# A change to a kernel

A Trainium2 kernel in raw Bass. Each change is traced through the code before it is run; then its result is given, and at the end why.

## The inputs

From the reference program:

~~~python
D_MODEL = 1024
BATCH = 1
SEQ = 1024
DEPTH = 1
HEAD_DIM = 64
SWA_Q_HEADS = 8
SWA_KV_HEADS = 2
SWA_GROUP = SWA_Q_HEADS // SWA_KV_HEADS
WINDOW = 128
SWA_BLOCK = 128
DIFF_HEADS = 4
DIFF_QBLOCK = 128
ROPE_THETA = 10000.0
N_EXPERTS = 32
TOP_K = 4
D_FF = D_MODEL
SWIGLU_LIMIT = 7.0
SWIGLU_ALPHA = 1.702
MOE_BLOCK = 128
RMS_EPS = 1e-5
SWA_Q_W = SWA_Q_HEADS * HEAD_DIM
SWA_KV_W = SWA_KV_HEADS * HEAD_DIM
DIFF_QK_W = DIFF_HEADS * 2 * HEAD_DIM
DIFF_V_W = DIFF_HEADS * 2 * HEAD_DIM
IN_SPLITS = (SWA_Q_W, SWA_KV_W, SWA_KV_W, DIFF_QK_W, DIFF_QK_W, DIFF_V_W, D_MODEL, D_MODEL)
IN_WIDTH = sum(IN_SPLITS)
kernel_name = "hybrid_swa_sink_diffattn_gated_moe"
_drawn_inputs = setup_inputs
def setup_inputs(seed: int = 0) -> dict:
    key = jax.random.key(seed)
    ks = jax.random.split(key, 22)
    n = lambda k, shape, s: jax.random.normal(k, shape, jnp.float32) * s
    L, D, E, F = DEPTH, D_MODEL, N_EXPERTS, D_FF
    return {
        "x": n(ks[0], (BATCH, SEQ, D), 1.0),
        "attn_norm_g": 1.0 + n(ks[1], (L, D), 0.01),
        "w_in": n(ks[2], (L, D, IN_WIDTH), D ** -0.5),
        "b_in": n(ks[3], (L, IN_WIDTH), 0.02),
        "swa_sinks": n(ks[4], (L, SWA_Q_HEADS), 0.5),
        "diff_lambda_q1": n(ks[5], (L, HEAD_DIM), 0.1),
        "diff_lambda_k1": n(ks[6], (L, HEAD_DIM), 0.1),
        "diff_lambda_q2": n(ks[7], (L, HEAD_DIM), 0.1),
        "diff_lambda_k2": n(ks[8], (L, HEAD_DIM), 0.1),
        "diff_subln_g": 1.0 + n(ks[9], (L, 2 * HEAD_DIM), 0.01),
        "w_swa_out": n(ks[10], (L, SWA_Q_W, D), SWA_Q_W ** -0.5),
        "w_diff_out": n(ks[11], (L, DIFF_V_W, D), DIFF_V_W ** -0.5),
        "w_o": n(ks[12], (L, D, D), D ** -0.5),
        "ffn_norm_g": 1.0 + n(ks[13], (L, D), 0.01),
        "router_w": n(ks[14], (L, D, E), D ** -0.5),
        "router_b": n(ks[15], (L, E), 0.01),
        "w1": n(ks[16], (L, E, D, 2 * F), D ** -0.5),
        "b1": n(ks[17], (L, E, 2 * F), 0.01),
        "w2": n(ks[18], (L, E, F, D), F ** -0.5),
        "b2": n(ks[19], (L, E, D), 0.01),
        "final_norm_g": 1.0 + n(ks[20], (D,), 0.01),
    }
def setup_inputs(seed=0):
    import zlib
    import numpy as np
    out = dict(_drawn_inputs(seed))
    spreads = {}
    factors = {'swa_sinks': 7.391,
     'diff_lambda_q1': 29.08,
     'diff_subln_g': 7.894,
     'b1': 8.0,
     'b2': 46.537,
     'final_norm_g': 200.0,
     'ffn_norm_g': 2.922,
     'router_b': 8.872}
    for name, (base, spread) in spreads.items():
        noise = np.random.default_rng([zlib.crc32(name.encode()), seed]).standard_normal(out[name].shape)
        drawn = base * np.exp(spread * noise) if base else spread * noise
        out[name] = __import__('jax').numpy.asarray(drawn.astype(out[name].dtype))
    for name, factor in factors.items():
        out[name] = (out[name] * factor).astype(out[name].dtype)
    return out
~~~

## The kernel

This version passes the check below. Parts that the changes do not touch are left out, as marked.

~~~python
import numpy as np
from contextlib import ExitStack
import concourse.bass as bass
from concourse import mybir
F32 = mybir.dt.float32
BF16 = mybir.dt.bfloat16
I32 = mybir.dt.int32
U32 = mybir.dt.uint32
ALU = mybir.AluOpType
ACT = mybir.ActivationFunctionType
AX = mybir.AxisListType
P = 128
D = 1024
S = 1024
NT = S // P
KD = D // P
HD = 64
SWA_HEADS, SWA_KV = 8, 2
DIFF_HEADS = 4
NEXP, TOPK = 32, 4
FF = 1024
EPS = 1e-5
ATT_SCALE = HD ** -0.5
LAM_INIT = 0.8 - 0.6
NEG = -1.0e30
C_QA, C_KA, C_VA, C_QB, C_KB, C_VB, C_GA, C_GB, C_END = 0, 512, 640, 768, 1280, 1792, 2304, 3328, 4352
NCAT = C_GA
CHUNKS = [(C_QA, 512), (C_KA, 256), (C_QB, 512), (C_KB, 512), (C_VB, 512)]
TURNED_CHUNKS = 4
# ... lines 30 to 36 stand in the diff
    causal = np.where(k <= q, 0.0, NEG).astype(np.float32)
    before = np.where(k > q, 0.0, NEG).astype(np.float32)
    pos = np.arange(S, dtype=np.float32)
    inv = np.float32(10000.0) ** (-np.arange(0, HD, 2, dtype=np.float32) / np.float32(HD))
    ang = (pos[:, None] * inv[None, :].astype(np.float32)).astype(np.float32)
    c, s = np.cos(ang).astype(np.float32), np.sin(ang).astype(np.float32)
    cos = np.concatenate([c, c], 1).reshape(NT, P, HD).transpose(1, 0, 2).reshape(P, NT * HD)
    sin = np.concatenate([-s, s], 1).reshape(NT, P, HD).transpose(1, 0, 2).reshape(P, NT * HD)
    return np.ascontiguousarray(np.concatenate([ident, before, causal], 1)), np.ascontiguousarray(np.concatenate([cos, sin], 1))
def units_before(kind, u):
    return sum(1 for x in UNITS[:u] if x[0] == kind)
def exps_before(u):
    return 2 * u + units_before("swa", u)
def low_turns(u):
    return u + units_before("swa", u)
def high_turns(u):
    return sum((2 if i else 0) if kind == "swa" else (1 if i > 3 else 0) for kind, i, _ in UNITS[:u])
SLABS = [(d, 0) for d in range(AHEAD)] + [(d, 1) for d in range(AHEAD)] + [(d, br) for d in range(AHEAD, KD) for br in range(2)]
SLOT_OF = [(n + 2, 1) if n < 2 else (n, 2) if n < 4 else (n % 4, n // 4 + 2 * (n % 4 // 2)) for n in range(len(SLABS))]
def gates_of(m):
    return [1] if m // 2 < AHEAD else [0, 1]
def gates_before(m, br):
    return sum(len(gates_of(x)) for x in range(m)) + gates_of(m).index(br)
def keys_of(unit):
    kind, i, _ = unit
    if kind == "diff":
        return list(range(i + 1))
    return [i - 1, i] if i else [0]
def program(nc, a):
    with ExitStack() as kept:
        tabs_s = kept.enter_context(nc.sbuf_tensor("tabs_s", [P, 3 * P], F32))
        reg_h = kept.enter_context(nc.sbuf_tensor("reg_h", [P, 8192], F32))
        reg_r = kept.enter_context(nc.sbuf_tensor("reg_r", [P, 3 * 8192], F32))
# ... lines 70 to 72 left out
def attention_half(nc, a, tabs_s, reg_h, reg_r, x_back):
# ... lines 74 to 77 left out
    with ctx:
        def sb(name, shape, dt=F32):
            return ctx.enter_context(nc.sbuf_tensor(name, shape, dt))
        def sem(name):
            return ctx.enter_context(nc.semaphore(name))
        pair = [ctx.enter_context(nc.psum_tensor(f"pair{i}", [P, 1024], F32)) for i in range(2)]
        bank = [pair[i // 2][:, 512 * (i % 2):512 * (i % 2 + 1)] for i in range(4)]
        bank += [ctx.enter_context(nc.psum_tensor(f"bank{i}", [P, 512], F32))[:, :] for i in range(4, 8)]
        ident, causal, band = tabs_s[:, 0:P], tabs_s[:, 2 * P:3 * P], tabs_s[:, P:3 * P]
# ... lines 87 to 98 left out
        lamv = sb("lamv", [P, 4 * HD])
        early = sb("early", [P, D + NCAT + 2 * NT * HD])
        g1_b = early[:, 0:D]
        bias_b = early[:, D:D + NCAT]
        cos_s = early[:, D + NCAT:D + NCAT + NT * HD].rearrange("p (t d) -> p t d", t=NT)
        sin_s = early[:, D + NCAT + NT * HD:].rearrange("p (t d) -> p t d", t=NT)
        reg_qa = sb("reg_qa", [P, 4096])
        reg_qb = sb("reg_qb", [P, 4096])
        reg_ka = sb("reg_ka", [P, 2048])
        reg_p = reg_r[:, 0:8192]
        reg_w = reg_r[:, 8192:16384]
        reg_kv = reg_r[:, 16384:]
        reg_g = sb("reg_g", [P, 2048])
        hT = reg_h[:, :].rearrange("p (k n) -> p k n", k=KD)
        x2 = reg_h[:, :].rearrange("p (t n) -> p t n", t=NT)
        qaT = reg_qa[:, :].rearrange("p (j n) -> p j n", j=4)
        qbT = reg_qb[:, :].rearrange("p (j n) -> p j n", j=4)
        kaT = reg_ka[:, 0:1024]
        va = reg_ka[:, 1024:2048].rearrange("p (t e) -> p t e", t=NT)
        kbT = reg_kv[:, 0:4096].rearrange("p (j n) -> p j n", j=4)
        vb = reg_kv[:, 4096:8192].rearrange("p (t e) -> p t e", t=NT)
        wo_s = reg_kv.rearrange("p (k n) -> p k n", k=KD)
        wch = [reg_w[:, i * 4096:(i + 1) * 4096] for i in range(2)]
        obn = reg_w[:, 4096:8192].rearrange("p (t j e) -> p t j e", t=NT, j=4)
        mixT = reg_w.rearrange("p (k n) -> p k n", k=KD)
        xin = [reg_p[:, i * 1024:(i + 1) * 1024] for i in range(2)]
        hn = [reg_p[:, 2048 + i * 1024:2048 + (i + 1) * 1024] for i in range(2)]
        junk = reg_p[:, 4096:5120]
        biased = [reg_p[:, 5120 + i * 512:5120 + (i + 1) * 512] for i in range(2)]
        roped = [reg_p[:, 6144 + i * 512:6144 + (i + 1) * 512] for i in range(2)]
        rot = [reg_p[:, 7168 + i * 512:7168 + (i + 1) * 512] for i in range(2)]
        probs = [[reg_p[:, (2 * b + c) * 1024:(2 * b + c + 1) * 1024] for c in range(2)] for b in range(2)]
        pT = [reg_p[:, 4096 + b * 1024:4096 + (b + 1) * 1024] for b in range(2)]
        junk_o = reg_p[:, 6144:6144 + P]
        w_sd = reg_p.rearrange("p (a j n) -> p a j n", a=2, j=4)
# ... lines 134 to 140 stand in the diff
        rms_ready = sem("rms_ready")
        h_ready = sem("h_ready")
        h_turned = sem("h_turned")
        hT_act, hT_dve = sem("hT_act"), sem("hT_dve")
        w_in_s = [sem("w_in0"), sem("w_in1")]
        proj_done, proj_taken = sem("proj_done"), sem("proj_taken")
# ... lines 147 to 152 stand in the diff
        pv_ready, o_taken = sem("pv_ready"), sem("o_taken")
        fill_done, fill_taken = sem("fill_done"), sem("fill_taken")
        subln_rms, scale_ready = sem("subln_rms"), sem("scale_ready")
        o_turned, obT_ready = sem("o_turned"), sem("obT_ready")
        wsd_in, wo_in = sem("wsd_in"), sem("wo_in")
        gw_in = [sem(f"gw_in{i}") for i in range(4)]
        gate_ready, gate_sig, y_ready, mix_done = sem("gate_ready"), sem("gate_sig"), sem("y_ready"), sem("mix_done")
        def gate_bank(m, br):
            return bank[br + 6 * (m % 2)]
        x_d = a["x"][0].rearrange("(t p) n -> t p n", p=P)
        w_in_d = a["w_in"][0].rearrange("(k p) n -> p k n", p=P)
        N_FIRST, N_ROPE, N_LATE = 2 * 16, 2 * 16, 10 * 16
        NPROJ = len(CHUNKS) * NT
        block = ctx.enter_context(nc.Block())
        @block.sync
        def _(sp):
            sp.dma_start(xin[0], x_d[0]).then_inc(x_in[0], 16)
            sp.dma_start(g1_b, a["attn_norm_g"][0].partition_broadcast(P)).then_inc(first_in, 16)
            sp.dma_start(tabs_s[:, :], tabs_d).then_inc(first_in, 16)
            sp.dma_start(xin[1], x_d[1]).then_inc(x_in[1], 16)
            def load_chunk(c):
                at, n = CHUNKS[c]
                if c >= 2:
                    sp.wait_ge(proj_done, NT * (c - 1))
                sp.dma_start(wch[c % 2][:, 0:8 * n].rearrange("p (k n) -> p k n", k=KD),
                             w_in_d[:, :, at:at + n]).then_inc(w_in_s[c % 2], 16)
            load_chunk(0)
            for t in range(2, NT):
                sp.wait_ge(h_ready, t - 1)
                sp.dma_start(xin[t % 2], x_d[t]).then_inc(x_in[t % 2], 16)
                if t == 3:
                    sp.dma_start(early[:, D + NCAT:], rope_d).then_inc(rope_in, 16)
                    sp.dma_start(bias_b, a["b_in"][0, 0:NCAT].partition_broadcast(P)).then_inc(rope_in, 16)
            load_chunk(1)
            for n, name in enumerate(("diff_lambda_q1", "diff_lambda_k1", "diff_lambda_q2", "diff_lambda_k2")):
                sp.dma_start(lamv[:, n * HD:(n + 1) * HD], a[name][0].partition_broadcast(P)).then_inc(late_in, 16)
# ... lines 189 to 194 left out
                                 a["b_in"][0, C_GA + 512 * n:C_GA + 512 * (n + 1)].rearrange("(k p) -> p k", p=P)).then_inc(late_in, 16)
            for c in range(2, len(CHUNKS)):
                load_chunk(c)
            w_ga_gb = [a["w_in"][0, :, at:at + D].rearrange("(k p) n -> p k n", p=P) for at in (C_GA, C_GB)]
            def load_gate(n):
                d, br = SLABS[n]
                slot, _ = SLOT_OF[n]
                sp.dma_start(ring[slot].rearrange("p (k n) -> p k n", k=KD),
                             w_ga_gb[br][:, :, d * P:(d + 1) * P]).then_inc(gw_in[slot], 16)
            load_gate(0)
            load_gate(1)
            for n in (2, 3):
                sp.wait_ge(fill_done, 2 * (n - 1))
                load_gate(n)
            sp.wait_ge(pv_ready, UNITS.index(("swa", NT - 1, 0)) + 1)
            load_gate(4)
            load_gate(5)
            for n in (6, 7):
                sp.wait_ge(fill_done, 2 * (n - 3))
                load_gate(n)
            w_swa = a["w_swa_out"][0].rearrange("(g j d) n -> g d j n", g=2, j=4)
            sp.wait_ge(pv_ready, NU)
            for g in range(2):
                sp.dma_start(w_sd[64 * g:64 * g + 64, 0, :, :], w_swa[g]).then_inc(wsd_in, 16)
            sp.dma_start(w_sd[:, 1, :, :], a["w_diff_out"][0].rearrange("(j p) n -> p j n", p=P)).then_inc(wsd_in, 16)
            sp.dma_start(wo_s, a["w_o"][0].rearrange("(k p) n -> p k n", p=P)).then_inc(wo_in, 16)
            for n in range(8, len(SLABS)):
                d, br = SLABS[n - 4]
                sp.wait_ge(gate_ready, gates_before(2 * d + 1, br) + 1)
                load_gate(n)
            sp.wait_ge(gate_ready, gates_before(2 * KD - 1, 1) + 1)
            for t in range(NT):
# ... lines 227 to 239 stand in the diff
        @block.scalar
        def _(act):
            def norm_rms(t):
                act.wait_ge(x_in[t % 2], 16 * (t // 2 + 1))
                act.activation(junk, xin[t % 2], ACT.Square, accum_out=ss1[:, t:t + 1])
                act.drain()
                act.activation(rms1[:, t:t + 1], ss1[:, t:t + 1], ACT.Sqrt, bias=eps_c, scale=1.0 / D).then_inc(rms_ready, 1)
            def store_h(t):
                act.wait_ge(h_turned, 2 * t + 1)
                act.activation(hT[:, 0:4, t * P:(t + 1) * P], bank[4 + 2 * (t % 2)][:, :].rearrange("p (k n) -> p k n", k=4),
                               ACT.Copy).then_inc(hT_act, 1)
            act.wait_ge(lam_dot, 1)
            def store_qk(n):
                c, t = divmod(n, NT)
                act.wait_ge(rope_turned, n + 1)
                b = bank[2 + n % 2]
                blk = slice(t * P, (t + 1) * P)
                if c == 1:
                    act.activation(kaT[:, blk], b[:, 0:P], ACT.Copy).then_inc(qk_stored, 1)
                else:
                    dst = {0: qaT, 2: qbT, 3: kbT}[c]
                    act.activation(dst[:, :, blk], b[:, :].rearrange("p (j n) -> p j n", j=4), ACT.Copy).then_inc(qk_stored, 1)
            for t in range(NT + 1):
                if t < NT:
                    norm_rms(t)
                if t >= 1:
                    store_h(t - 1)
                if t >= 3:
                    store_qk(t - 3)
            for n in range(NT - 2, TURNED_CHUNKS * NT):
                store_qk(n)
            act.wait_ge(lam_dot, 3)
            act.activation(lam_e, lam_s, ACT.Exp).then_inc(lam_exp, 1)
            def exps(u):
                kind, i, j = UNITS[u]
                n = len(keys_of(UNITS[u])) * P
                for c in range(2):
                    act.wait_ge(max_ready, 2 * u + c + 1)
                    if c == 0 and u >= 2:
                        act.wait_ge(low_turned, low_turns(u - 1))
                        act.wait_ge(high_turned, high_turns(u - 1))
                    if kind == "swa":
                        for h in range(4):
                            at = 4 * c + h
                            ins = act.activation(probs[u % 2][c][:, h * n:(h + 1) * n], pair[c][:, h * n:(h + 1) * n], ACT.Exp,
                                                 bias=nm8[:, at:at + 1], scale=ATT_SCALE, accum_out=ls8[:, at:at + 1])
                        ins.then_inc(exp_ready, 1)
                    else:
                        s = 2 * (u % 2) + c
                        act.activation(probs[u % 2][c][:, 0:n], pair[c][:, 0:n], ACT.Exp, bias=nm[:, s:s + 1],
                                       scale=ATT_SCALE, accum_out=lsum[:, s:s + 1]).then_inc(exp_ready, 1)
                if kind == "swa":
                    act.wait_ge(sinks_ready, i + 1)
                    act.activation(se8, sk8, ACT.Exp).then_inc(exp_ready, 1)
            def store_p(u):
                kind, i, j = UNITS[u]
                if kind == "swa":
                    for c in range(2):
                        act.wait_ge(low_turned, low_turns(u) + c + 1)
                        act.activation(pT_s[c][:, 0:512], bank[4][:, :], ACT.Copy).then_inc(pT_act, 1)
                    return
                w = min(len(keys_of(UNITS[u])) * P, 512)
                act.wait_ge(low_turned, low_turns(u) + 1)
                if u >= 2:
                    act.wait_ge(pv_ready, u - 1)
# ... lines 305 to 318 stand in the diff
                act.activation(mixT[:, d, half * 512:(half + 1) * 512], bank[7], ACT.Copy).then_inc(fill_taken, 1)
            act.wait_ge(late_in, N_LATE)
            filled = [sum(FILLS[:u]) // KD for u in range(NU + 1)]
            for u in range(NU + 2):
                if 1 <= u <= NU and filled[u] > filled[u - 1]:
# ... lines 324 to 329 stand in the diff
                    finish(u - 2)
            act.drain()
            act.activation(rmsb, ssb, ACT.Sqrt, bias=eps_c, scale=1.0 / (2 * HD)).then_inc(subln_rms, 1)
            for i in range(NT):
                act.wait_ge(o_turned, i + 1)
                act.activation(qbT[:, :, i * P:(i + 1) * P], bank[4 + i % 2].rearrange("p (j q) -> p j q", j=4),
                               ACT.Copy, scale=sub_c).then_inc(obT_ready, 1)
            for m in range(2 * KD):
                d, half = m // 2, m % 2
                for br in range(2):
                    if br in gates_of(m):
                        act.wait_ge(gate_ready, gates_before(m, br) + 1)
                        src = gate_bank(m, br)
                    else:
                        act.wait_ge(fill_taken, m + 1)
                        src = mixT[:, d, half * 512:(half + 1) * 512]
                    if m >= 2:
                        act.wait_ge(mix_done, m - 1)
                    act.activation(sg[m % 2][br], src, ACT.Sigmoid,
                                   bias=gate_bias[:, 8 * br + d:8 * br + d + 1]).then_inc(gate_sig, 1)
        @block.vector
        def _(dve):
            dve.memset(eps_c, EPS).then_inc(lam_dot, 1)
            def norm(t):
                dve.wait_ge(rms_ready, t + 1)
                dve.reciprocal(rstd1[:, t:t + 1], rms1[:, t:t + 1])
                dve.drain()
                if t >= 2:
                    dve.wait_ge(h_turned, 2 * (t - 1))
                dve.scalar_tensor_tensor(out=hn[t % 2], in0=xin[t % 2], scalar=rstd1[:, t:t + 1], in1=g1_b,
                                         op0=ALU.mult, op1=ALU.mult).then_inc(h_ready, 1)
            def store_h(t):
# ... lines 362 to 364 left out
            def bias_and_rope(n):
# ... lines 366 to 371 left out
                if c == 4:
                    dve.tensor_tensor(vb[:, t, :], b[:, :], bias_b[:, at:at + w], ALU.add).then_inc(proj_taken, 1)
# ... lines 374 to 378 left out
                dve.tensor_tensor(x[:, 0:w], b[:, 0:w], bias_b[:, at:at + w], ALU.add).then_inc(proj_taken, 1)
                dve.drain()
                heads = w // HD
# ... lines 382 to 385 left out
                for h in range(2):
                    dve.tensor_tensor(rv[:, :, h, :], xv[:, :, 1 - h, :],
                                      sv[:, h, :].unsqueeze(1).to_broadcast([P, heads, HD // 2]), ALU.mult)
                dve.drain()
                dve.tensor_tensor(x[:, 0:w].rearrange("p (h e) -> p h e", h=heads), x[:, 0:w].rearrange("p (h e) -> p h e", h=heads),
                                  cos_s[:, t, :].unsqueeze(1).to_broadcast([P, heads, HD]), ALU.mult)
# ... lines 392 to 408 left out
            for n in range(NT - 1, NPROJ):
                bias_and_rope(n)
            dve.wait_ge(late_in, N_LATE)
            for n in range(2):
                dve.tensor_tensor_reduce(junk_o[:, n * HD:(n + 1) * HD], lamv[:, 2 * n * HD:(2 * n + 1) * HD],
                                         lamv[:, (2 * n + 1) * HD:(2 * n + 2) * HD], 1.0, 0.0, ALU.mult, ALU.add,
                                         lam_s[:, n:n + 1]).then_inc(lam_dot, 1)
            dve.tensor_scalar(neg_sinks, sinks, -1.0, None, ALU.mult)
            dve.tensor_scalar(sub_c, sub_c, 1.0 - LAM_INIT, None, ALU.mult)
# ... lines 418 to 421 left out
            def maxima(u):
                kind, i, j = UNITS[u]
                n = len(keys_of(UNITS[u])) * P
                for c in range(2):
                    dve.wait_ge(score_ready, 2 * u + c + 1)
                    if kind == "swa":
# ... lines 428 to 432 left out
                        dve.scalar_tensor_tensor(out=nm8[:, 4 * c:4 * c + 4], in0=mx8[:, 4 * c:4 * c + 4], scalar=-ATT_SCALE,
                                                 in1=neg_sinks[:, 4 * c:4 * c + 4], op0=ALU.mult, op1=ALU.min).then_inc(max_ready, 1)
# ... lines 435 to 441 left out
                    if n > P:
                        dve.tensor_scalar(nm[:, s:s + 1], mx[:, s:s + 1], coef[:, c:c + 1], -ATT_SCALE, ALU.max, ALU.mult).then_inc(max_ready, 1)
                    else:
                        dve.tensor_scalar(nm[:, s:s + 1], mx[:, s:s + 1], -ATT_SCALE, None, ALU.mult).then_inc(max_ready, 1)
                if kind == "swa":
                    dve.drain()
                    dve.tensor_tensor(sk8, sinks, nm8, ALU.add).then_inc(sinks_ready, 1)
            def mix(u):
                kind, i, j = UNITS[u]
                n = len(keys_of(UNITS[u])) * P
                dve.wait_ge(exp_ready, exps_before(u + 1))
                if kind == "swa":
                    dve.tensor_tensor(ls8, ls8, se8, ALU.add)
                    dve.drain()
                    if i:
                        dve.wait_ge(diag_ready, 2 * i)
                    dve.reciprocal(r8, ls8).then_inc(r_ready, 1)
                    return
                s = 2 * (u % 2)
                r = rinv[:, 2 * (u % 4):2 * (u % 4) + 2]
                dve.reciprocal(r, lsum[:, s:s + 2])
                dve.drain()
                dve.scalar_tensor_tensor(out=mix_c[:, u % 2:u % 2 + 1], in0=lsum[:, s:s + 1], scalar=neg_lam, in1=r[:, 1:2],
                                         op0=ALU.mult, op1=ALU.mult)
                dve.drain()
                pr = probs[u % 2]
                dve.scalar_tensor_tensor(out=pr[0][:, 0:n], in0=pr[1][:, 0:n], scalar=mix_c[:, u % 2:u % 2 + 1], in1=pr[0][:, 0:n],
                                         op0=ALU.mult, op1=ALU.add).then_inc(mix_ready, 1)
            def store_p(u):
                kind, i, j = UNITS[u]
                n = len(keys_of(UNITS[u])) * P
                if kind == "swa" and i:
                    for c in range(2):
                        dve.wait_ge(high_turned, high_turns(u) + c + 1)
                        dve.tensor_copy(pT_s[c][:, 512:1024], bank[5][:, :]).then_inc(pT_dve, 1)
                elif kind == "diff" and n > 512:
                    dve.wait_ge(high_turned, high_turns(u) + 1)
# ... lines 479 to 489 stand in the diff
            dve.reciprocal(rstdb, rmsb)
            dve.drain()
            for i in range(NT):
                if i >= 2:
                    dve.wait_ge(o_turned, i - 1)
                dve.tensor_tensor(diag[i % 2], ident.unsqueeze(1).to_broadcast([P, 4, P]),
                                  rstdb[:, 4 * i:4 * i + 4].unsqueeze(2).to_broadcast([P, 4, P]), ALU.mult).then_inc(scale_ready, 1)
            for m in range(2 * KD):
                d, half = m // 2, m % 2
                for br in range(2):
                    dve.wait_ge(gate_sig, 2 * m + br + 1)
                    dve.wait_ge(y_ready, 2 * m + br + 1)
                    g = sg[m % 2][br]
                    ins = dve.tensor_tensor(g, g, bank[2 + br + 2 * (m % 2)], ALU.mult)
                dve.drain()
                dve.tensor_tensor(mixT[:, d, half * 512:(half + 1) * 512], sg[m % 2][0], sg[m % 2][1], ALU.add).then_inc(mix_done, 1)
        @block.tensor
        def _(pe):
            pe.wait_ge(first_in, N_FIRST)
            def turn_h(t):
                pe.wait_ge(h_ready, t + 1)
                for half in range(2):
                    if t >= 2:
                        pe.wait_ge(hT_act if half == 0 else hT_dve, t - 1)
                    for k in range(4):
                        ins = pe.transpose(bank[4 + 2 * (t % 2) + half][:, k * P:(k + 1) * P],
                                           hn[t % 2][:, (4 * half + k) * P:(4 * half + k + 1) * P], ident)
                    ins.then_inc(h_turned, 1)
            def project(n):
                c, t = divmod(n, NT)
                w = CHUNKS[c][1]
                if t == 0:
                    pe.wait_ge(w_in_s[c % 2], 16 * (c // 2 + 1))
                if n >= 2:
                    pe.wait_ge(proj_taken, n - 1)
# ... lines 525 to 531 left out
            def turn_rope(n):
                c, t = divmod(n, NT)
                if c >= TURNED_CHUNKS:
                    return
                pe.wait_ge(rope_ready, n + 1)
                if n >= 2:
                    pe.wait_ge(qk_stored, n - 1)
                for j in range(1 if c == 1 else 4):
                    ins = pe.transpose(bank[2 + n % 2][:, j * P:(j + 1) * P], roped[n % 2][:, j * P:(j + 1) * P], ident)
                ins.then_inc(rope_turned, 1)
            for t in range(NT):
                turn_h(t)
                if t >= 1:
                    project(t - 1)
                if t >= 2:
                    turn_rope(t - 2)
            for n in range(NT - 1, NPROJ):
                project(n)
                turn_rope(n - 1)
            turn_rope(NPROJ - 1)
            def scores(u):
                kind, i, j = UNITS[u]
                keys = keys_of(UNITS[u])
                k0, n = keys[0] * P, len(keys) * P
                if kind == "swa":
                    for c in range(2):
                        if u >= 1:
                            pe.wait_ge(exp_ready, exps_before(u - 1) + c + 1)
                    for h in range(4):
                        for c in range(2):
                            ins = pe.matmul(pair[c][:, h * n:(h + 1) * n], qaT[64 * c:64 * c + 64, h, i * P:(i + 1) * P],
                                            kaT[64 * c:64 * c + 64, k0:k0 + n], start=True, stop=True)
                            if h == 3:
                                ins.then_inc(score_ready, 1)
                    return
# ... lines 567 to 597 stand in the diff
                    ins = pe.transpose(bank[4 + m // 4][:, (m % 4) * P:(m % 4 + 1) * P],
                                       probs[u % 2][0][:, m * P:(m + 1) * P], ident)
                    if m == min(n, 4) - 1:
                        ins.then_inc(low_turned, 1)
                    elif m == n - 1:
                        ins.then_inc(high_turned, 1)
            def product(u):
                kind, i, j = UNITS[u]
                keys = keys_of(UNITS[u])
# ... lines 607 to 615 stand in the diff
                                            pT_s[c][:, m * 512:(m + 1) * 512], start=(m == 0), stop=(m == len(keys) - 1))
                else:
                    for m, kt in enumerate(keys):
                        ins = pe.matmul(bank[6][:, 0:P], pT[u % 2][:, m * P:(m + 1) * P], vb[:, kt, j * P:(j + 1) * P],
                                        start=(m == 0), stop=(m == len(keys) - 1))
                ins.then_inc(pv_ready, 1)
            def fill(at, n):
                for x in range(at, at + n):
                    g, k = divmod(x, KD)
                    d, half = divmod(g, 2)
                    slot, use = SLOT_OF[d]
                    if k == 0:
                        pe.wait_ge(gw_in[slot], 16 * use)
                        if g:
                            pe.wait_ge(fill_taken, g)
                    ins = pe.matmul(bank[7], ring[slot].rearrange("p (k n) -> p k n", k=KD)[:, k, :],
                                    hT[:, k, half * 512:(half + 1) * 512], start=(k == 0), stop=(k == KD - 1))
                    if k == KD - 1:
                        ins.then_inc(fill_done, 1)
            def gates(m):
                d, half = m // 2, m % 2
                for br in gates_of(m):
                    slot, use = SLOT_OF[SLABS.index((d, br))]
                    pe.wait_ge(gw_in[slot], 16 * use)
                    if m >= 2:
                        pe.wait_ge(gate_sig, 2 * (m - 2) + br + 1)
                    for k in range(KD):
                        ins = pe.matmul(gate_bank(m, br), ring[slot].rearrange("p (k n) -> p k n", k=KD)[:, k, :],
                                        hT[:, k, half * 512:(half + 1) * 512], start=(k == 0), stop=(k == KD - 1))
                    ins.then_inc(gate_ready, 1)
            def branches(m):
                d, half = m // 2, m % 2
                for br in range(2):
                    if m >= 2:
                        pe.wait_ge(mix_done, m - 1)
                    oT = (qaT, qbT)[br]
                    for j in range(4):
                        ins = pe.matmul(bank[2 + br + 2 * (m % 2)], w_sd[:, br, j, d * P:(d + 1) * P],
                                        oT[:, j, half * 512:(half + 1) * 512], start=(j == 0), stop=(j == 3))
                    ins.then_inc(y_ready, 1)
# ... lines 656 to 671 stand in the diff
                    pe.wait_ge(obT_ready, i - 1)
                for j in range(4):
                    ins = pe.matmul(bank[4 + i % 2][:, j * P:(j + 1) * P], obn[:, i, j, :], diag[i % 2][:, j, :], start=True, stop=True)
                ins.then_inc(o_turned, 1)
            pe.wait_ge(fill_taken, 2 * AHEAD)
            gates(1)
            pe.wait_ge(wsd_in, 48)
            pe.wait_ge(obT_ready, NT)
            for m in range(2 * KD):
                if m + 2 < 2 * KD:
                    gates(m + 2)
                branches(m)
            pe.wait_ge(wo_in, 16)
QB = 32
NG = P // QB
NPAD = 168
NBLOCKS = S * TOPK // QB + NEXP
PAIRS = NBLOCKS // 2
ROWS = S + QB
DG = D // NG
FG = FF // NG
TABROWS = NEXP * S + 6 * QB
W1P, W2P = 8, 4
SWIGLU_LIMIT, SWIGLU_ALPHA = 7.0, 1.702
def expert_constants():
    p = np.arange(P)
    f = np.zeros((P, 640), np.float32)
    f[:, 0:32] = np.arange(32)[None, :]
    f[:, 32:64] = 32 * np.arange(32)[None, :]
    f[:, 64:96] = S * np.arange(32)[None, :]
    f[:, 96:96 + NPAD] = np.arange(NPAD)[None, :]
    f[:, 264:264 + 32] = (p[:, None] <= np.arange(32)[None, :])
# ... lines 704 to 716 left out
def expert_half(nc, a, tabs_s, reg_h, reg_r, x_back):
# ... lines 718 to 722 left out
    ident = tabs_s[:, 0:P]
    xn_d = nc.dram_tensor("xn_rows", [ROWS, D], F32, kind="Internal").ap()
    acc_d = nc.dram_tensor("acc_rows", [ROWS, D], F32, kind="Internal").ap()
    tab_d = nc.dram_tensor("slot_rows", [TABROWS, 2], I32, kind="Internal").ap()
    xn_parts = xn_d.rearrange("r (j c) -> (r j) c", j=NG)
    acc_parts = acc_d.rearrange("r (j c) -> (r j) c", j=NG)
    with ExitStack() as ctx:
        def sb(name, shape, dt=F32):
            return ctx.enter_context(nc.sbuf_tensor(name, shape, dt))
        def sem(name):
            return ctx.enter_context(nc.semaphore(name))
        bank = [ctx.enter_context(nc.psum_tensor(f"xbank{i}", [P, 512], F32)) for i in range(8)]
# ... lines 735 to 949 left out
        def _(act):
# ... lines 951 to 958 left out
            def store_xn(t):
# ... lines 960 to 962 left out
                act.activation(xnT[t % 2][:, 0:4, :], bank[4 + 2 * (t % 2)][:, :].rearrange("p (k n) -> p k n", k=4), ACT.Copy).then_inc(xnT_act, 1)
# ... lines 964 to 982 left out
            def weigh_y(n, b):
                act.wait_ge(y_done, n + 1)
                act.wait_ge(rows_added, n * 16 + 16)
                act.activation(yrow[b], y_bank[b][:, 0:DG], ACT.Copy, scale=gate_a[:, bass.ds(n, 1), 1]).then_inc(y_taken, 1)
# ... lines 987 to 1011 left out
        def _(dve):
# ... lines 1013 to 1032 left out
            def norm(t):
# ... lines 1034 to 1042 left out
                for j in range(NG):
                    ins = dve.scalar_tensor_tensor(out=xn[t % 2][:, j * DG:(j + 1) * DG].rearrange("p (k q) -> p k q", q=QB),
                                                   in0=x2[:, t, :].rearrange("p (k j q) -> p j k q", j=NG, q=QB)[:, j],
                                                   scalar=rstd2[:, t:t + 1], in1=g2_b.rearrange("p (k j q) -> p j k q", j=NG, q=QB)[:, j],
                                                   op0=ALU.mult, op1=ALU.mult)
# ... lines 1048 to 1053 left out
            def best(t):
# ... lines 1055 to 1060 left out
                dve.tensor_scalar(ntop[:, t:t + 1], top[:, t, 0:1], -1.0, None, ALU.mult)
# ... lines 1062 to 1069 left out
            def place(t):
# ... lines 1071 to 1075 left out
                dve.tensor_tensor(placed[:, :, :], hot[t % 2][:, :, :], row_of[:, :].unsqueeze(1).to_broadcast([P, TOPK, NEXP]), ALU.mult)
                dve.tensor_scalar(pay_f[:, t, :, 1], ex[:, t, :], rexs[:, t:t + 1], None, ALU.mult)
# ... lines 1078 to 1112 left out
            dve.tensor_scalar(listf[0:1, 0, :], bank[2][0:1, 128:128 + NPAD], float(NEXP - 1), 16.0, ALU.min, ALU.mult)
            dve.drain()
            dve.scalar_tensor_tensor(out=listf[0:1, 1, :], in0=e_all[0:1, :], scalar=float(S), in1=iota_qn[0:1, :],
                                     op0=ALU.mult, op1=ALU.add)
# ... lines 1117 to 1119 left out
            dve.scalar_tensor_tensor(out=listi[0:1, 1, :], in0=bank[6][0:1, 0:NPAD], scalar=-float(QB), in1=listf[0:1, 1, :],
                                     op0=ALU.mult, op1=ALU.add)
# ... lines 1122 to 1124 left out
            dve.tensor_scalar(listi[0:1, 3, :], listf[0:1, 3, :], 2.0, None, ALU.mult)
# ... lines 1126 to 1131 left out
            def swiglu(n, b):
# ... lines 1133 to 1136 left out
                dve.scalar_tensor_tensor(out=ul, in0=ul, scalar=1.0, in1=gl, op0=ALU.add, op1=ALU.mult)
                dve.drain()
                dve.wait_ge(sig_ready, n + 1)
                dve.tensor_tensor(act_s, ul, sg, ALU.mult)
# ... lines 1141 to 1173 left out
            for t in range(NT):
# ... lines 1175 to 1177 left out
                dve.scalar_tensor_tensor(out=fin[t], in0=fin[t], scalar=rstd3[:, t:t + 1], in1=fin_g,
                                         op0=ALU.mult, op1=ALU.mult).then_inc(f_ready, 1)
        @block.tensor
        def _(pe):
            def turn_xn(t):
                pe.wait_ge(xn_ready, t + 1)
                for half in range(2):
                    if t >= 2:
                        pe.wait_ge(xnT_act if half == 0 else xnT_dve, t - 1)
                    for k in range(4):
                        ins = pe.transpose(bank[4 + 2 * (t % 2) + half][:, k * P:(k + 1) * P],
                                           xn[t % 2][:, (4 * half + k) * P:(4 * half + k + 1) * P], ident)
# ... lines 1190 to 1286 left out
def kernel(**inputs):
# ... lines 1288 to 1291 left out
    for name in _INS:
        v = np.ascontiguousarray(inputs[name])
        arrays[f"in_{name}"] = v
        args[name] = nc.dram_tensor(f"in_{name}", v.shape, mybir.dt.from_np(v.dtype), kind="ExternalInput").ap()
    args["out"] = nc.dram_tensor("out_rows", (1, S, D), F32, kind="ExternalOutput").ap()
# ... lines 1297 to 1299 left out
~~~

## The check

Each version is built for the chip and then run in the instruction-level simulator with its race detector on. The run must end, and the outputs must be finite and agree with the reference within bounds. A version can fail by a data race, a semaphore race, a deadlock, NaN or inf, wrong values, a read of memory that it has not written, or a refusal by the build. The simulator fills memory that was never written with NaN and refuses most reads of bytes that still belong to an earlier tile. The race detector takes semaphore waits and drains, with what follows from them, as order. Queue order serves between TensorE's matmuls and transposes, except in the row-tile case below; on another engine it does not order a compute instruction's write after an earlier compute instruction's read, whatever the distance. It also counts as data races, when nothing orders them, two engines on one PSUM bank and 32-partition quadrant, reads included; two matmuls from different row tiles of one tiling mode into one bank and quadrant; and two Pool instructions in which different Q7 cores both read or both write the same 16 partitions, the cores being counted from each operand's start partition. A wait on an engine's compute instruction covers its earlier compute instructions. Most reads of SBUF or PSUM bytes last written under another tensor's name are refused, padding included.

## Change 1, to the kernel above

~~~diff
--- before.py
+++ after.py
@@ -30,7 +30,7 @@
 UNITS = [(kind, i, j) for i in range(NT) for kind, j in [("swa", 0)] + [("diff", j) for j in range(4)]]
 NU = len(UNITS)
 AHEAD = 4
-FILLS = [2] * 15 + [2, 2, 2, 1, 1] * 2 + [2, 2, 1, 1, 1] + [2, 1, 1, 1, 1] + [1, 1, 1, 1, 1]
+FILLS = [4, 3, 3, 2, 2] + [3, 3, 2, 2, 2] + [2] * 5 + [2, 2, 2, 1, 1] + [2, 2, 1, 1, 1] + [1] * 5 + [1, 1, 1, 1, 0] * 2
 def shape_constants():
     q, k = np.arange(P)[:, None], np.arange(P)[None, :]
     ident = np.eye(P, dtype=np.float32)
@@ -134,7 +134,8 @@
         ring = [reg_ka[:, 0:1024], reg_ka[:, 1024:2048], reg_g[:, 0:1024], reg_g[:, 1024:2048]]
         pT_s = [early[:, c * 1024:(c + 1) * 1024] for c in range(2)]
         diag = [early[:, 2048 + c * 512:2048 + (c + 1) * 512].rearrange("p (j q) -> p j q", j=4) for c in range(2)]
-        junk_q = early[:, 3072:3072 + P]
+        junk_q, ones = early[:, 3072:3072 + P], early[:, 3200:3200 + HD]
+        rows = early[:, 3328:3840]
         sg = [[early[:, (2 * b + c) * 512:(2 * b + c + 1) * 512] for c in range(2)] for b in range(2)]
         first_in, rope_in, late_in = sem("first_in"), sem("rope_in"), sem("late_in")
         x_in = [sem("x_in0"), sem("x_in1")]
@@ -147,6 +148,7 @@
         rope_ready, rope_turned, qk_stored = sem("rope_ready"), sem("rope_turned"), sem("qk_stored")
         lam_dot, lam_exp = sem("lam_dot"), sem("lam_exp")
         score_ready, max_ready, exp_ready = sem("score_ready"), sem("max_ready"), sem("exp_ready")
+        ones_ready, rows_done, rows_taken, swa_taken = sem("ones_ready"), sem("rows_done"), sem("rows_taken"), sem("swa_taken")
         sinks_ready, r_ready, diag_ready = sem("sinks_ready"), sem("r_ready"), sem("diag_ready")
         mix_ready, low_turned, high_turned = sem("mix_ready"), sem("low_turned"), sem("high_turned")
         pT_act, pT_dve = sem("pT_act"), sem("pT_dve")
@@ -227,13 +229,14 @@
                 sp.dma_start(x2[:, t, :], x_d[t]).then_inc(x_back[t], 16)
         @block.gpsimd
         def _(pool):
+            pool.wait_ge(proj_taken, NPROJ)
+            pool.memset(ones, 1.0).then_inc(ones_ready, 1)
             for u in range(NU):
                 kind, i, j = UNITS[u]
                 if kind == "swa":
                     pool.wait_ge(r_ready, i + 1)
                     if i:
-                        pool.wait_ge(low_turned, low_turns(u))
-                        pool.wait_ge(high_turned, high_turns(u))
+                        pool.wait_ge(pv_ready, UNITS.index(("swa", i - 1, 0)) + 1)
                     for c in range(2):
                         pool.tensor_tensor(diag[c], ident.unsqueeze(1).to_broadcast([P, 4, P]),
                                            r8[:, 4 * c:4 * c + 4].unsqueeze(2).to_broadcast([P, 4, P]), ALU.mult).then_inc(diag_ready, 1)
@@ -305,14 +308,17 @@
                 act.activation(pT[u % 2][:, 0:w], bank[4][:, 0:w], ACT.Copy).then_inc(pT_act, 1)
             def finish(u):
                 kind, i, j = UNITS[u]
+                if kind == "swa":
+                    return
                 act.wait_ge(pv_ready, u + 1)
-                if kind == "swa":
-                    act.activation(qaT[:, :, i * P:(i + 1) * P], bank[6][:, :].rearrange("p (j q) -> p j q", j=4),
-                                   ACT.Copy).then_inc(o_taken, 1)
-                    return
                 r = rinv[:, 2 * (u % 4):2 * (u % 4) + 1]
                 act.activation(junk_q, bank[6][:, 0:P], ACT.Square, scale=r, accum_out=ssb[:, 4 * i + j:4 * i + j + 1])
                 act.activation(obn[:, i, j, :], bank[6][:, 0:P], ACT.Copy, scale=r).then_inc(o_taken, 1)
+            def take_rows(i):
+                act.wait_ge(rows_done, i + 1)
+                if i:
+                    act.wait_ge(swa_taken, i)
+                act.activation(rows, bank[4], ACT.Copy).then_inc(rows_taken, 1)
             def take_fill(g):
                 d, half = divmod(g, 2)
                 act.wait_ge(fill_done, g + 1)
@@ -324,6 +330,8 @@
                     take_fill(filled[u - 1])
                 if u < NU:
                     exps(u)
+                if u >= 2 and UNITS[u - 2][0] == "swa":
+                    take_rows(UNITS[u - 2][1])
                 if 1 <= u <= NU:
                     store_p(u - 1)
                 if u >= 2:
@@ -479,11 +487,19 @@
                     if u >= 2:
                         dve.wait_ge(pv_ready, u - 1)
                     dve.tensor_copy(pT[u % 2][:, 512:n], bank[5][:, 0:n - 512]).then_inc(pT_dve, 1)
+            def divide(u):
+                kind, i, j = UNITS[u]
+                dve.wait_ge(pv_ready, u + 1)
+                dve.wait_ge(rows_taken, i + 1)
+                dve.tensor_tensor(qaT[:, :, i * P:(i + 1) * P], bank[6][:, :].rearrange("p (j q) -> p j q", j=4),
+                                  rows.rearrange("p (j q) -> p j q", j=4), ALU.mult).then_inc(swa_taken, 1)
             for u in range(NU + 1):
                 if 1 <= u <= NU:
                     mix(u - 1)
                 if u < NU:
                     maxima(u)
+                if u >= 2 and UNITS[u - 2][0] == "swa":
+                    divide(u - 2)
                 if 1 <= u <= NU:
                     store_p(u - 1)
             dve.wait_ge(subln_rms, 1)
@@ -567,31 +583,29 @@
                 for c in range(2):
                     if u >= 1:
                         pe.wait_ge(exp_ready, exps_before(u - 1) + c + 1)
-                    for h in range(0, n, 512):
-                        w = min(512, n - h)
+                for h in range(0, n, 512):
+                    w = min(512, n - h)
+                    for c in range(2):
                         ins = pe.matmul(pair[c][:, h:h + w], qbT[64 * c:64 * c + 64, j, i * P:(i + 1) * P],
                                         kbT[64 * c:64 * c + 64, j, k0 + h:k0 + h + w], start=True, stop=True)
-                    ins.then_inc(score_ready, 1)
-            def turn_p(u):
+                        if h + w == n:
+                            ins.then_inc(score_ready, 1)
+            def turn_p(u, c=0):
                 kind, i, j = UNITS[u]
                 n = len(keys_of(UNITS[u]))
-                if u >= 1:
-                    pe.wait_ge(pT_act, low_turns(u))
-                    if high_turns(u):
-                        pe.wait_ge(pT_dve, high_turns(u))
+                if u + c:
+                    pe.wait_ge(pT_act, low_turns(u) + c)
+                    if high_turns(u) + (c if i else 0):
+                        pe.wait_ge(pT_dve, high_turns(u) + (c if i else 0))
+                if u and UNITS[u - 1][0] == "swa":
+                    pe.wait_ge(rows_taken, units_before("swa", u))
                 if kind == "swa":
-                    for c in range(2):
-                        pe.wait_ge(diag_ready, 2 * i + c + 1)
-                        if c:
-                            pe.wait_ge(pT_act, low_turns(u) + 1)
-                            if i:
-                                pe.wait_ge(pT_dve, high_turns(u) + 1)
-                        for m in range(n):
-                            for h in range(4):
-                                ins = pe.matmul(bank[4 + m][:, h * P:(h + 1) * P],
-                                                probs[u % 2][c][:, (h * n + m) * P:(h * n + m + 1) * P], diag[c][:, h, :],
-                                                start=True, stop=True)
-                            ins.then_inc(low_turned if m == 0 else high_turned, 1)
+                    pe.wait_ge(exp_ready, exps_before(u) + c + 1)
+                    for m in range(n):
+                        for h in range(4):
+                            ins = pe.transpose(bank[4 + m][:, h * P:(h + 1) * P],
+                                               probs[u % 2][c][:, (h * n + m) * P:(h * n + m + 1) * P], ident)
+                        ins.then_inc(low_turned if m == 0 else high_turned, 1)
                     return
                 pe.wait_ge(mix_ready, u + 1 - units_before("swa", u + 1))
                 for m in range(n):
@@ -607,9 +621,17 @@
                 pe.wait_ge(pT_act, low_turns(u + 1))
                 if high_turns(u + 1):
                     pe.wait_ge(pT_dve, high_turns(u + 1))
+                if u >= 2:
+                    pe.wait_ge(o_taken, u - units_before("swa", u))
                 if u >= 1:
-                    pe.wait_ge(o_taken, u)
+                    pe.wait_ge(swa_taken, units_before("swa", u))
                 if kind == "swa":
+                    if i == 0:
+                        pe.wait_ge(ones_ready, 1)
+                    pe.wait_ge(diag_ready, 2 * i + 2)
+                    for c in range(2):
+                        ins = pe.matmul(bank[4][64 * c:64 * c + 64, :], ones, diag[c].rearrange("p j q -> p (j q)"), start=True, stop=True)
+                    ins.then_inc(rows_done, 1)
                     for m, kt in enumerate(keys):
                         for c in range(2):
                             ins = pe.matmul(bank[6][64 * c:64 * c + 64, :], va[:, kt, c * HD:(c + 1) * HD],
@@ -656,16 +678,22 @@
             pe.wait_ge(qk_stored, TURNED_CHUNKS * NT)
             pe.wait_ge(proj_taken, NPROJ)
             for u in range(NU + 2):
+                kinds = [UNITS[u - back][0] if 0 <= u - back < NU else None for back in range(3)]
                 if u < NU:
                     scores(u)
                 if u >= 2:
                     product(u - 2)
+                if kinds[2] == "swa":
+                    fill(sum(FILLS[:u]), FILLS[u])
                 if 1 <= u <= NU:
                     turn_p(u - 1)
-                if u < NU:
+                if kinds[0] and kinds[2] != "swa":
                     fill(sum(FILLS[:u]), FILLS[u])
+                if kinds[1] == "swa":
+                    turn_p(u - 1, 1)
             gates(0)
-            pe.wait_ge(o_taken, NU)
+            pe.wait_ge(o_taken, 4 * NT)
+            pe.wait_ge(swa_taken, NT)
             for i in range(NT):
                 pe.wait_ge(scale_ready, i + 1)
                 if i >= 2:
~~~

### Trace

1. The hunks, in order.
 - FILLS: new split of the gate fills over the 40 units; `fill`, `filled`, `take_fill`, bank 7, `fill_done`, `fill_taken`.
 - Views: `ones` = early[3200:3264], `rows` = early[3328:3840]; four semaphores `ones_ready`, `rows_done`, `rows_taken`, `swa_taken`.
 - Pool: memset of `ones` after `proj_taken`; `diag` rewrites now wait on `pv_ready`.
 - ACT: `finish` skips swa units; `take_rows` copies bank 4 to `rows`, called after `exps(u)`.
 - DVE: `divide` multiplies bank 6 by `rows` into qaT.
 - PE diff scores: loop order over column halves and c changed.
 - PE `turn_p`: takes c, uses transposes instead of diag matmuls, waits `exp_ready` and `rows_taken`.
 - PE `product`: split `o_taken`/`swa_taken` waits, ones matmuls into bank 4.
 - PE main loop: `fill` moves before `turn_p(u-1)` when unit u-2 is swa; second half `turn_p(u-1, 1)` after `fill`; final waits changed.

2. FILLS total. The rows sum to 14, 12, 10, 8, 7, 5, 4, 4, which is 64 = 2 * AHEAD * KD, over 40 entries. The total is right. No entry exceeds 8, so `filled` rises by at most one per unit. The prefix sums begin 0, 4, 7, 10, 12, 14, 17, 20, 22, 24, 26.

3. New views. `early` is 1024 + 2304 + 1024 = 4352 wide. `ones` lies in bias_b (1024 to 3328) and `rows` in the cos columns (3328 to 3840). Are the old readers finished? Bias readers are DVE adds that increment `proj_taken`; Pool waits `proj_taken` at NPROJ, and a wait on an engine's compute instruction covers its earlier compute instructions. The printed rope multiply, which reads cos, precedes the chunk 4 adds on DVE. `rows` is written only after `rows_done`, which follows `ones_ready`. Both views belong to the tensor `early`, so the name is unchanged. This closes on `pool.wait_ge(proj_taken, NPROJ)`.

4. Operands of the ones matmul. Output bank[4][64c:64c+64, 0:512] is 512 fp32, one bank; the stationary is [128, 64] and the moving operand [128, 512]. The Trainium skill's TensorE page allows column tiles at output partitions 0 and 64. K is 128, so no row tiles differ. `divide` takes only one PSUM input, bank 6, and writes qaT in SBUF, which is legal for VectorE. Pool touches no PSUM.

5. First trips, units 0 (swa, i = 0) and 1 (diff, i = 0).
 - PE u=0: `scores(0)`, then `fill(0, 4)`: x = 0..3 of group 0, no `fill_taken` wait since g = 0.
 - PE u=1: kinds are diff, swa, None. `scores(1)`; `turn_p(0)` waits `exp_ready` 1 and raises `low_turned` to 1; `fill(4, 3)` runs x = 4..6, still group 0; `turn_p(0, 1)` waits `pT_act` 1, which ACT's `store_p(0)` gives after `low_turned` 1, then raises `low_turned` to 2.
 - ACT u=1: `filled[1]` = 0, no fill; `exps(1)`; `store_p(0)` takes both halves, `pT_act` = 2.
 Does anything stick here? No: the half turned after the fill meets no `fill_taken` wait, since the fill stays within group 0.

6. PE at u=2. kinds are diff, diff, swa. `scores(2)` waits on exps of unit 1, available. `product(0)`: `pT_act` 2 is met, `ones_ready` 1 is met, `diag_ready` 2 comes from Pool after `r_ready` 1 (DVE `mix(0)`). It issues the ones matmuls (`rows_done` = 1) and the product (`pv_ready` = 1). For bank 4, `store_p(0)` has read both halves before that, by the `pT_act` wait. This part proceeds.

7. Then, because `if kinds[2] == "swa":` holds, PE runs `fill(7, 3)` before `turn_p(1)`. Its x values are 7, 8, 9. At x = 7, g = 0, k = 7: `fill_done` becomes 1. At x = 8, g = 1, k = 0, so `pe.wait_ge(fill_taken, g)` demands `fill_taken` >= 1. Who raises it, and when? Only `take_fill`, called by ACT under `if 1 <= u <= NU and filled[u] > filled[u - 1]`. `filled` is 0 at 0, 1 and 2 (sums 0, 4, 7) and 1 at 3 (10 // 8). So `take_fill(0)` is called at ACT's u=3, not at u=2.

8. Can ACT reach u=3 meanwhile? At u=2 it runs `exps(2)`: needs `max_ready` from DVE `maxima(2)`, and `low_turned` >= low_turns(1) = 1 + 1 = 2, `high_turned` >= 0; all met. `take_rows(0)` needs `rows_done` 1, met by step 6. Next is `store_p(1)`, a diff unit: `act.wait_ge(low_turned, low_turns(u) + 1)` = 3. The third `low_turned` increment is made by `turn_p(1)`, which PE issues in u=2 after `fill(7, 3)`. PE is held inside that fill.

9. The cycle is therefore PE (`fill_taken` >= 1 in `fill(7, 3)`) waiting for ACT's u=3, and ACT (`low_turned` >= 3 in `store_p(1)`) waiting for PE's `turn_p(1)`. Could DVE or another engine raise either? `fill_taken` appears only in `take_fill`, `low_turned` only in `turn_p`. DVE's `store_p(1)` for n = 128 does nothing, so it does not release ACT. The cycle is closed on every schedule. In the old order, `turn_p(u-1)` came before `fill`, so ACT could finish its iteration and reach the next `take_fill`; the old crossing of a group within a fill was harmless.

10. Later places, briefly. Unit index u = 6 also matters: kinds[1] is swa, and `fill(17, 3)` runs x = 17..19, no crossing. u = 7 has x = 20, 21, no crossing. At u = 5 the prefix goes 14 to 17, crossing at x = 16, but there `turn_p(4)` precedes the fill and no half is left after it, so only u = 2 traps among these early units.

11. `turn_p` waits: for u = 1, `rows_taken` >= 1 protects bank 4 until ACT has copied the row scales; ACT gives that in `take_rows(0)` before `store_p(1)`. That pair is in a workable order. `product(u)` with u = 1 needs `swa_taken` 1 from `divide(0)`, which needs `pv_ready` 1 and `rows_taken` 1. It is sound too.

12. Pool's replaced wait: the diag tiles of swa unit i-1 are read by the ones matmuls, which precede the matmul carrying `pv_ready`; `pool.wait_ge(pv_ready, UNITS.index(("swa", i - 1, 0)) + 1)` covers them. The final waits `o_taken` 4 * NT = 32 and `swa_taken` 8 match 32 diff and 8 swa units.

13. Weighing: no race was found in the printed lines before u = 2. The stop in u = 2 does not depend on timing, because both waits sit on in-order queues and each one's only increment stands behind the other. Forecast: the run is expected to stop with PE inside `fill(7, 3)` and ACT inside `store_p(1)`, a deadlock.

Verdict before the run: it deadlocks (chance of passing: 2 in 100).

### Result

The version deadlocked.

~~~text
DeadlockException: Deadlock detected!
simulate(): machine quiescent with 17 timeline(s) still parked — deadlock:
  Core 0: PE waits for ACT, ACT waits for PE.
  The program has branches, so an instruction said to be still to come may never run.
  Core 0: PE is stuck at I-2961 (Matmult, kernel.py:653): fill_taken (Sem145) is 0 and must be >= 1. ACT I-315 (Activation, kernel.py:325) would add 1, but comes 1 instruction after I-313, where ACT is stuck; 7 more instructions would add to it.
  Core 0: ACT is stuck at I-313 (Activation, kernel.py:308): low_turned (Sem138) is 2 and must be >= 3. PE I-2966 (Matmult, kernel.py:612) would add 1, but comes 3 instructions after I-2961, where PE is stuck; 45 more instructions would add to it.
  Core 0: PL is stuck at I-139 (EventSemaphore, just before kernel.py:241): r_ready (Sem135) is 1 and must be >= 2. DVE I-1465 (Reciprocal, kernel.py
~~~

## Trying a fix

Steps 7 to 9 found this: PE's `fill_taken` (0, needs 1) is the wait inside `fill(7, 3)`; ACT's `low_turned` (2, needs 3) is `store_p(1)`. Group 0 must end before unit 2's fill. Moving one matmul to unit 1 supplies that; no other early-placed fill crosses. The Pool line is cut.

~~~diff
--- before.py
+++ after.py
@@ -31,5 +31,5 @@
 NU = len(UNITS)
 AHEAD = 4
-FILLS = [4, 3, 3, 2, 2] + [3, 3, 2, 2, 2] + [2] * 5 + [2, 2, 2, 1, 1] + [2, 2, 1, 1, 1] + [1] * 5 + [1, 1, 1, 1, 0] * 2
+FILLS = [4, 4, 2, 2, 2] + [3, 3, 2, 2, 2] + [2] * 5 + [2, 2, 2, 1, 1] + [2, 2, 1, 1, 1] + [1] * 5 + [1, 1, 1, 1, 0] * 2
 def shape_constants():
     q, k = np.arange(P)[:, None], np.arange(P)[None, :]
~~~

The sum stays 64, and `filled[2]` becomes 1, so `take_fill(0)` opens ACT's iteration 2, whose predecessor needs only both halves of `turn_p(0)`. The fill in PE's iteration 2 can then start group 1. Fills at indices 1 or 2 modulo 5 never cross a group; index 5 crosses after its turn. The main risk is a race around `rows` or bank 4 that the early stop hid; the printed waits appear to cover both. Chance of passing: 91 in 100.

The patched version passed the check.

The run confirms that moving one fill matmul from entry 2 to entry 1 cures the deadlock; it was not run on a chip. No wait is added, and the order of calls that change 1 set up stays. "Group 0 must end before unit 2's fill" is false: ending with that fill also avoids the crossing. "Needs only both halves of `turn_p(0)`" is false: `exps(1)` also waits for `max_ready`.

## Why change 1 failed

By the code, a fill that PE issues ahead of a turn which ACT's same iteration needs may not both finish a group and start the next: `take_fill` comes an iteration later. Before the change, `turn_p(u-1)` stood ahead of every fill, and no fill crossed a group inside. A chip would hang too (not run): the Trainium skill's hang page names an unsatisfiable set of semaphore waits as a cause.

The trace in hindsight. Steps 7 to 9 decided it and their numbers recount. Step 9 is false in "the old crossing of a group within a fill was harmless": the old sums hit 8, 16, 24, 32, 40, 48 and 56 exactly, so no fill crossed a group inside. Step 13 is false in "each one's only increment": the message gives 7 further increments of `fill_taken` and 45 of `low_turned`; what stands behind the other is the next one. Step 10 holds: in the patched version the fill of u = 5 still crosses at x = 16, and the run passes. The failing run shows that steps 5 and 6 let the run reach u = 2. The reads of `early` in step 3 rested partly on lines left out. The patched version showed no second fault.

To carry over. When work that waits for another engine's evacuation is moved ahead of work that engine needs, or its per-trip counts are re-split, run the running sums against the trip in which the evacuation is issued, and look for a group boundary inside the moved call.
